# A change to a kernel

A Trainium2 kernel in Tile for eight cores. Each change is traced through the code before it is run; then its result is given, and at the end why.

## The inputs

From the reference program:

~~~python
D_MODEL = 1024
BATCH = 1
SEQ = 256
DEPTH = 2
GRID_W = 64
CTX_LEN = 256
EPS = 1e-6
ROPE_THETA = 10000.0
Q_BLOCK = 128
N_MOD = 6
CHUNK = 128
A_GROUPS = 4
A_WIDTH = 512
A_HEAD = A_WIDTH // A_GROUPS
B_WIDTH = 512
POOL_WINDOWS = (2, 4, 8, 16)
B_GROUP = B_WIDTH // len(POOL_WINDOWS)
AB_IN = 2 * A_WIDTH + B_WIDTH
AB_OUT = A_WIDTH + B_WIDTH
HEAD_DIM = 64
C_HEADS = 8
C_KV_HEADS = 2
C_Q = C_HEADS * HEAD_DIM
C_KV = C_KV_HEADS * HEAD_DIM
D_HEADS = 8
D_NOPE = 64
D_ROPE = 32
D_V = 64
Q_RANK = 384
KV_RANK = 256
OFF_KC = C_Q
OFF_VC = OFF_KC + C_KV
OFF_CQ = OFF_VC + C_KV
OFF_CKV = OFF_CQ + Q_RANK
OFF_KR = OFF_CKV + KV_RANK
CD_IN = OFF_KR + D_ROPE
CD_OUT = C_HEADS * HEAD_DIM + D_HEADS * D_V
D_FF = 2816
N_EXPERTS = 8
TOP_K = 2
D_FF_EXPERT = 2816
kernel_name = "hybrid_diffusion_prefix_trunk"
_drawn_inputs = setup_float32
def setup_float32(seed: int = 0) -> dict:
    key = jax.random.key(0)
    ks = iter(jax.random.split(key, 32))
    n_even = (DEPTH + 1) // 2
    n_odd = DEPTH // 2
    D = D_MODEL
    def nrm(shape, scale):
        return scale * jax.random.normal(next(ks), shape, jnp.float32)
    def gain(shape):
        return 1.0 + 0.1 * jax.random.normal(next(ks), shape, jnp.float32)
    return {
        "x": nrm((BATCH, SEQ, D), 1.0),
        "c": nrm((BATCH, D), 1.0),
        "ctx": nrm((BATCH, CTX_LEN, D), 1.0),
        "c_ctx": nrm((D,), 1.0),
        "ada_w": nrm((DEPTH, D, N_MOD * D), D ** -0.5),
        "ada_b": nrm((DEPTH, N_MOD * D), 0.02),
        "ab_w_in": nrm((n_even, D, AB_IN), D ** -0.5),
        "a_v_gain": gain((n_even, A_WIDTH)),
        "a_w_s": nrm((n_even, A_GROUPS, CHUNK, CHUNK), CHUNK ** -0.5),
        "a_b_s": gain((n_even, A_GROUPS, CHUNK)),
        "b_w_pool": nrm((n_even, len(POOL_WINDOWS), B_GROUP, B_GROUP), B_GROUP ** -0.5),
        "b_scale": gain((n_even, B_WIDTH)),
        "ab_w_out": nrm((n_even, AB_OUT, D), AB_OUT ** -0.5),
        "ffn_w_gate": nrm((n_even, D, D_FF), D ** -0.5),
        "ffn_w_up": nrm((n_even, D, D_FF), D ** -0.5),
        "ffn_w_down": nrm((n_even, D_FF, D), D_FF ** -0.5),
        "cd_w_in": nrm((n_odd, D, CD_IN), D ** -0.5),
        "c_q_gain": gain((n_odd, HEAD_DIM)),
        "c_k_gain": gain((n_odd, HEAD_DIM)),
        "d_cq_gain": gain((n_odd, Q_RANK)),
        "d_ckv_gain": gain((n_odd, KV_RANK)),
        "d_w_uq": nrm((n_odd, Q_RANK, D_HEADS * (D_NOPE + D_ROPE)), Q_RANK ** -0.5),
        "d_w_ukv": nrm((n_odd, KV_RANK, D_HEADS * (D_NOPE + D_V)), KV_RANK ** -0.5),
        "cd_w_out": nrm((n_odd, CD_OUT, D), CD_OUT ** -0.5),
        "moe_router": nrm((n_odd, D, N_EXPERTS), D ** -0.5),
        "moe_w_gate": nrm((n_odd, N_EXPERTS, D, D_FF_EXPERT), D ** -0.5),
        "moe_w_up": nrm((n_odd, N_EXPERTS, D, D_FF_EXPERT), D ** -0.5),
        "moe_w_down": nrm((n_odd, N_EXPERTS, D_FF_EXPERT, D), D_FF_EXPERT ** -0.5),
        "final_gain": gain((D,)),
    }
def setup_float32(seed=0):
    import zlib
    import numpy as np
    out = dict(_drawn_inputs(seed))
    spreads = {}
    factors = {'c_q_gain': 8.0, 'c_k_gain': 7.016, 'd_cq_gain': 3.794}
    for name, (base, spread) in spreads.items():
        noise = np.random.default_rng([zlib.crc32(name.encode()), seed]).standard_normal(out[name].shape)
        drawn = base * np.exp(spread * noise) if base else spread * noise
        out[name] = __import__('jax').numpy.asarray(drawn.astype(out[name].dtype))
    for name, factor in factors.items():
        out[name] = (out[name] * factor).astype(out[name].dtype)
    return out
def setup_inputs():
    return {k: jnp.asarray(v).astype(jnp.bfloat16) for k, v in setup_float32(0).items()}
~~~

## The kernel

This version passes the check below. Parts that the changes do not touch are left out, as marked.

~~~python
import numpy as np
import concourse.bass as bass
from concourse import mybir
BF = mybir.dt.bfloat16
F32 = mybir.dt.float32
H = mybir.dt.float16
I32 = mybir.dt.int32
ACT = mybir.ActivationFunctionType
OP = mybir.AluOpType
AX = mybir.AxisListType
G = [list(range(8))]
A8 = ("core_a", "core_b", "hbm")
EPS = 1e-6
NE = 8
FS = 352
MT = [(0, 128), (128, 128), (256, 96)]
MX = [0, 128, 224]
def input_shard_spec():
    return {
        "ada_w": (None, None, A8),
        "ada_b": (None, A8),
        "a_w_s": (None, None, ("core_b", "hbm"), None),
# ... lines 23 to 45 left out
def _rope(rot):
    ax = rot // 2
    t = np.arange(256)
    inv = 10000.0 ** (-np.arange(0, ax, 2, dtype=np.float32) / ax)
    ang = np.concatenate([(t // 64)[:, None] * inv, (t % 64)[:, None] * inv], -1).astype(np.float32)
    return np.cos(ang), np.sin(ang)
# ... lines 52 to 64 left out
def kernel(tc, ins, outs):
    nc = tc.nc
    V, S, T, P = nc.vector, nc.scalar, nc.tensor, nc.gpsimd
# ... lines 68 to 72 left out
    def sbpool(name, **kw):
        p = tc.sbuf_pool(name=name, bufs=1, **kw)
        es.append(p)
        return p.__enter__()
# ... lines 77 to 79 left out
    def phase(name):
        if cur[0] is not pers:
            es.pop().__exit__(None, None, None)
        cur[0] = sbpool(name, reuse_waits="tile") if name else pers
    psp = tc.psum_pool(name="ps", bufs=8)
    pp = psp.__enter__()
    def bank(dt=F32):
        return pp.tile([128, 512 if dt == F32 else 1024], dt, name="bank", tag="bank")
    PERS = set("cm zero iota1 iotaf eps dum xc s16a s16b vrow rtb gqk rtr ident triu onesD ones1 ct cth sil silf vec mine0 mine1 mt0 mt1 mods0 mods1 "
               "sc1_0 sc2_0 sc1_1 sc2_1 xT tmp sq hN rb h2 h1 rtf hb hm lg top nv0 ex".split())
    nrs = [0]
    def table(f, src=None):
        return S.activation(dum[:], eps[0:1, 0:1] if src is None else src, f, bias=eps[0:1, 0:1], scale=0.0)
    def rsq(dst, src, after=None):
        nrs[0] += 1
        t = at(list(dst.shape), F32, f"rsq{nrs[0]}")
        i = S.activation(t[:], src, ACT.Sqrt, bias=eps[0:dst.shape[0], 0:1])
        if after is not None:
            tc.add_manual_dep(i.ins, after.ins.name, NOSYNC, reason="table order")
        V.reciprocal(dst, t[:])
    def wt(shape, off, name, dt=BF):
        return wp.tile(shape, dt, name=name, tag=name, offset=off)
    def at(shape, dt, name, **kw):
        return (pers if name in PERS else cur[0]).tile(shape, dt, name=name, tag=name, **kw)
# ... lines 104 to 111 left out
    NOSYNC = mybir.DependencyInfo(mybir.DependencyClass.NoSync, mybir.DependencyReason.DATA)
    SYNC = mybir.DependencyInfo(mybir.DependencyClass.Sync, mybir.DependencyReason.DATA)
    gate = [None]
    depth = [2]
    def ldw(out, in_):
        i = ld(out=out, in_=in_)
        if gate[0] is not None:
            tc.add_manual_dep(i.ins, gate[0].ins.name, SYNC, reason="bulk load behind the exchange")
        if len(bulk) >= depth[0]:
            tc.add_manual_dep(i.ins, bulk[-depth[0]].ins.name, SYNC, reason="bulk load depth")
        bulk.append(i)
    def lds(out, in_):
        i = ld(out=out, in_=in_)
        tc.add_manual_dep(i.ins, bulk[-1].ins.name, NOSYNC, reason="small load behind the bulk load")
    xd, cd_ = ins["x"], ins["ctx"]
    vrow = at([96, 128], BF, "vrow")
    def lds2(out, in_):
        lds(out, in_)
    la = nc.scalar.dma_start
    GU = 11328
    DN = 6144
# ... lines 133 to 143 left out
    def kp(src):
        return src.rearrange("(k p) n -> p k n", p=128)
# ... lines 146 to 150 left out
    def rows(p):
        return nc.s_assert_within(32 * p - 8 + 8 * ((7 - p) // 7) - 8 * (p // 7), 0, 208), nc.s_assert_within(128 * (p // 4), 0, 128)
    def own(p):
        return nc.s_assert_within(8 - 8 * ((7 - p) // 7) + 8 * (p // 7), 0, 16)
    def vload(a, b, src, q=nc.sync.dma_start):
        q(out=vrow[a:b, :], in_=src.rearrange("(k p) -> k p", p=128))
# ... lines 157 to 165 left out
    for q, p, src, tt in chunks:
        q(out=tt[:], in_=src[0, bass.ds(rows(p)[1], 128), :])
    ldw(out=w_ada0[:, 4:8, :], in_=kp(ada[0, 512:1024, :]))
    for v, (q, p, src, tt) in enumerate(chunks):
        q(out=th[48 * v:48 * v + 48, :], in_=src[0, bass.ds(rows(p)[0], 48), :])
    win = ins["ab_w_in"]
    def ld_in(i):
        for h in range(2):
            ldw(out=w_in[i][:, 4 * h:4 * h + 4, :], in_=kp(win[0, 512 * h:512 * h + 512, 512 * i:512 * i + 512]))
    w_gu = [wt([128, 16 * FS], e * GU, f"w_gu{e}") for e in range(NE)]
    w_dn = [wt([128, 3, 1024], 8 * GU + e * DN, f"w_dn{e}") for e in range(NE)]
    def ld_down(dst, src):
        ldw(out=dst[:, 0:2, :], in_=src[0:256, :].rearrange("(m p) n -> p m n", p=128))
        ldw(out=dst[0:96, 2, :], in_=src[256:352, :])
    def ld_gu(es_, parts=(0, 1)):
        for e in es_:
            for a in parts:
                nm = ("moe_w_gate", "moe_w_up")[a]
                ldw(out=w_gu[e][:, 8 * FS * a:8 * FS * a + 8 * FS].rearrange("p (k n) -> p k n", k=8), in_=kp(ins[nm][0, e]))
    ld_in(1)
    idh = cm[:, 0:128]
    ident = at([128, 128], BF, "ident")
    V.tensor_copy(ident[:], cm[:, 0:128])
    triu = at([128, 128], BF, "triu")
    onesD = at([128, 128], BF, "onesD")
    V.memset(onesD[:], 1.0 / 1024)
    zero = at([128, 128], BF, "zero")
    V.memset(zero[:], 0.0)
    ones1 = at([128, 128], BF, "ones1")
    V.memset(ones1[:], 1.0)
    iota1 = at([128, 256], BF, "iota1")
    P.iota(iota1[:], [[1, 256]], base=1, channel_multiplier=0, allow_small_or_imprecise_dtypes=True)
    iotaf = at([128, 512], H, "iotaf")
    P.iota(iotaf[:], [[1, 512]], base=1, channel_multiplier=0, allow_small_or_imprecise_dtypes=True)
    vt_ps = bank(BF)
    T.transpose(vt_ps[:, 0:16], vrow[0:16, :], ident[0:16, 0:16])
# ... lines 202 to 205 left out
    table(ACT.Sqrt, cth[0:1, 0:1])
    V.tensor_scalar(cth[:], cth[:], 0.5, 0.5, OP.mult, OP.add)
    V.tensor_mul(ct[:], ct[:], cth[:])
    sil = at([128, 8, 4], BF, "sil")
# ... lines 210 to 219 left out
    def warm(n, after, bk_=None):
        ps = bank() if bk_ is None else bk_
        for i in range(n):
            m_ = T.matmul(ps[:], zero[:], iotaf[:], start=True, stop=True)
            tc.add_manual_dep(m_.ins, after.ins.name, SYNC, reason="clock keep-alive")
    mis = []
    def ada_mods(l, w):
        ps = bank()
        pv = ps[:, 0:24].rearrange("p (i v) -> p i v", v=4)
        T.matmul(ps[:, 0:24], zero[:], iotaf[:, 0:24], start=True, stop=False, skip_group_check=True)
        for k in range(8):
            for i in range(6):
                T.matmul(pv[:, i, :], w[:, k, 128 * i:128 * i + 128], sil[:, k, :], start=False, stop=(k == 7), skip_group_check=True)
        m = at([128, 6, 2], F32, f"mine{l}")
        t = at([128, 6, 2], F32, f"mt{l}")
        vb = vec[:, 16 + 6 * l:22 + 6 * l].unsqueeze(2).to_broadcast([128, 6, 2])
        V.tensor_add(t[:], pv[:, :, 2:4], vb)
        mi = V.tensor_add(m[:], pv[:, :, 0:2], t[:])
# ... lines 238 to 240 left out
        M = every[:].rearrange("p r (i v) -> p (r i) v", v=2)
# ... lines 242 to 246 left out
    def xchg(out, in_, src=None, **kw):
        with tc.collective(replica_groups=G, shared_outs=[out], sems=1) as cc:
            (recv,) = cc.sems
            inc = cc.remote_dma_broadcast_einops(out, in_, remote_sem=recv, **kw)
            gate[0] = src or cc.last_trigger
            cc.wait_inc(recv, inc, acquire=[out])
    def xchg2(outs_, ins_, src=None, **kw):
        with tc.collective(replica_groups=G, shared_outs=[o[:] for o in outs_], sems=2) as cc:
            incs = [cc.remote_dma_broadcast_einops(o[:], i, remote_sem=r, **kw) for o, i, r in zip(outs_, ins_, cc.sems)]
            gate[0] = src or cc.last_trigger
            for o, r, n in zip(outs_, cc.sems, incs):
                cc.wait_inc(r, n, acquire=[o[:]])
    def gather(out, in_, pat, src=None, **kw):
        xchg(out, in_, src, repeat=pat, **kw)
    def a2a(out, in_, src=None, pat="R p S f -> S p R f"):
        xchg(out, in_, src, rearrange=pat)
# ... lines 263 to 266 left out
    def msq(i):
        t, n = tiles[i]
        return S.activation(junk[0:n, :], t[0:n, :], ACT.Square, scale=1.0 / 32, accum_out=ms[0:n, i:i + 1])
# ... lines 270 to 280 left out
    pt = at([96, 4, 64], H, "pt")
    lds(pt[:], c_pool[bass.ds(pid, 1), :, :, :].rearrange("a p g t -> (a p) g t"))
    bsb = at([128, 4, 32], BF, "bsb")
    lds(bsb[:], ins["a_b_s"][0:1].flatten().partition_broadcast(128).rearrange("a (g p) -> a g p", g=4))
# ... lines 285 to 294 left out
    def token_t(i):
# ... lines 296 to 298 left out
        tc.add_manual_dep(ti.ins, mis[0].ins.name, NOSYNC, reason="modulation vectors first")
        pst = bank(H)
        pv = pst[:].rearrange("p (k t) -> p k t", k=8)
        for k in range(8):
            T.transpose(pv[:, k, 0:n], tn[0:n, 128 * k:128 * k + 128], idh[0:n, 0:n])
        if i:
            S.copy(out=hCH[i][:], in_=pv[:, :, 0:n])
        else:
            V.tensor_copy(hCH[i][:], pv[:, :, 0:n])
# ... lines 308 to 318 left out
    V.tensor_copy(xT[:].rearrange("p k (v t) -> p k v t", v=2),
                  pv[:, :, 0:96].rearrange("p k (v t) -> p k v t", v=2)[:, :, :, bass.ds(own(nc.vector.partition_id()), 32)])
    hH = hCH[2][:].rearrange("p k (v t) -> p k v t", v=2)
    def mod1(ap, k, v, eng):
        sc, sh = m0["sc1"][:, k, v:v + 1], m0["sh1"][:, k, v:v + 1]
        if eng == 2:
            P.tensor_scalar(ap, ap, sc, sh, OP.mult, OP.add)
        elif eng:
            S.activation(ap, ap, ACT.Identity, bias=sh, scale=sc)
        else:
            V.tensor_scalar(ap, ap, sc, sh, OP.mult, OP.add)
    for v in range(2):
        for k in range(8):
# ... lines 332 to 346 left out
    for g in range(4):
        for k in range(8):
            T.matmul(pu[:, g, :], w_in[0][:, k, 128 * g:128 * g + 128], hH[:, k, :, bass.ds(oT_, 32)], start=(k == 0), stop=(k == 7), skip_group_check=True)
    ug = at([128, 4, 64], F32, "ug")
    ugi = S.activation(ug[:], pu, ACT.Gelu)
# ... lines 352 to 364 left out
    zb = at([96, 512], H, "zb")
    S.copy(out=zb[:], in_=psz[0:96, :])
    cat = at([128, 8, 64], H, "cat")
    psp_ = bank()
    ppv = psp_[:, 0:256].rearrange("p (g t) -> p g t", g=4)
    for g in range(4):
        T.matmul(ppv[:, g, :], zb[:, 128 * g:128 * g + 128], pt[:, g, :], start=True, stop=True, skip_group_check=True)
    pool_t = at([128, 4, 64], H, "pool_t")
    S.copy(out=pool_t[:], in_=ppv)
    wsv = at([128, 2, 4, 32], H, "wsv")
    for v in range(2):
# ... lines 376 to 378 left out
    for g in range(4):
        for v in range(2):
            T.matmul(psv[:, g, v, :], vg[v][:, 128 * g:128 * g + 128], wsv[:, v, g, :], start=True, stop=True, skip_group_check=True)
    sb = at([128, 4, 2, 32], F32, "sb")
    for g in range(4):
        V.scalar_tensor_tensor(sb[:, g], psv[:, g], vgain[:, g:g + 1], bsb[:, g, :].unsqueeze(1).to_broadcast([128, 2, 32]), OP.mult, OP.add)
    V.tensor_mul(cat[:, 0:4, :], sb[:].rearrange("p g v t -> p g (v t)"), ug[:])
    psy = bank()
    pyv = psy[:, 0:256].rearrange("p (g t) -> p g t", g=4)
    for g in range(4):
        T.matmul(pyv[:, g, :], wpl[:, g, :], pool_t[:, g, :], start=True, stop=True, skip_group_check=True)
    V.tensor_mul(cat[:, 4:8, :], pyv, bscale.unsqueeze(2).to_broadcast([128, 4, 64]))
    tmp = at([128, 8, 64], F32, "tmp")
    def vb(a):
        return a.unsqueeze(3).to_broadcast([128, 8, 2, 32])
    def v4(a):
        return a.rearrange("p k (v t) -> p k v t", v=2)
# ... lines 396 to 400 left out
    def resid(pss_, g, n=64, sc=None, st=None, np_=4, out=None, sh=None, wm=(0, 0)):
        st = bank() if st is None else st
        w = 8 // np_
        def bc(a, q):
            if n == 64:
                return a[:, q, :].unsqueeze(3).to_broadcast([128, q.stop - q.start, 2, 32])
            return a[:, q, 0:1].to_broadcast([128, q.stop - q.start, 32])
        def v4(a, q):
            return a[:, q, 0:n].rearrange("p k (v t) -> p k v t", v=2) if n == 64 else a[:, q, 0:n]
# ... lines 410 to 422 left out
        for h in (0, 4):
            q = slice(h, h + 4)
            last[0] = V.tensor_mul(hN[:, q, 0:n], xc[:, q, 0:n], rb[:, 0:n].unsqueeze(1).to_broadcast([128, 4, n]))
            if sh is not None:
                last[0] = V.tensor_add(v4(hN if out is None else out, q), v4(hN, q), bc(sh, q))
    pm2 = [bank(), bank()]
    for b_ in pm2:
        T.matmul(b_[:, 0:256], zero[:], iotaf[:, 0:256], start=True, stop=False, skip_group_check=True)
    for kh in (0, 4):
        for j in range(8):
            for k in range(kh, kh + 4):
                T.matmul(pm2[j // 4][:, 64 * (j % 4):64 * (j % 4) + 64], w_out[:, k, 128 * j:128 * j + 128], cat[:, k, :], start=False, stop=(k == 7), skip_group_check=True)
    h2 = at([128, 8, 64], H, "h2")
    resid(pm2, m0["g1"], 64, m0["sc2"], out=h2, sh=m0["sh2"], wm=(0, 9))
    table(ACT.Silu, rb[0:1, 0:1])
    warm(4, last[0])
    phase("ph_ffn")
# ... lines 440 to 449 left out
    rtb = at([64, 192], F32, "rtb")
    lds(rtb[:], c_rope[bass.ds(pid, 1), :, :].rearrange("a p t -> (a p) t"))
    gqk = at([64, 4, 64], BF, "gqk")
    for i, nm in enumerate(("c_q_gain", "c_k_gain")):
        g = ins[nm][0:1, :].flatten().partition_broadcast(64)
        lds(gqk[:, 2 * i, :], g)
        lds(gqk[:, 2 * i + 1, 0:32], g[:, 32:64])
# ... lines 457 to 462 left out
    for m, (o, n) in enumerate(MT):
        pg, pu_ = bank(), bank()
        for w, ps in ((w_fg, pg), (w_fu, pu_)):
            for k in range(8):
                T.matmul(ps[0:n, :], w[:, k, o:o + n], H2v[k // 4][:, :, k % 4, :], start=(k == 0), stop=(k == 7))
        S.activation(sg[0:n, :], pg[0:n, :], ACT.Silu)
        V.tensor_mul(fact[0:n, m, :], sg[0:n, :], pu_[0:n, :])
    table(ACT.Sqrt, fact[0:1, 2, 0:1])
# ... lines 471 to 474 left out
    for hf in range(2):
        for j in range(4 * hf, 4 * hf + 4):
# ... lines 477 to 480 left out
            if j % 2:
                pi = S.copy(out=part[hf][:, :, j % 4, :], in_=src)
            else:
                V.tensor_copy(part[hf][:, :, j % 4, :], src)
# ... lines 485 to 489 left out
    for hf in range(2):
        ps = bank()
        for r in range(8):
            T.matmul(ps[:, 0:256], idh, fr[hf][:, r, :], start=(r == 0), stop=(r == 7))
        psf.append(ps)
        if hf == 0:
# ... lines 496 to 498 left out
    for h0, hn, gi in ((0, 8, 0), (8, 2, 2)):
        for z in range(2):
            P.tensor_mul(tabs[:, z, h0:h0 + hn, :], rtb[:, 64 * z:64 * z + 64].unsqueeze(1).to_broadcast([64, hn, 64]),
                         gqk[:, gi + z, :].unsqueeze(1).to_broadcast([64, hn, 64]))
    vr3 = bank(BF)
    T.transpose(vr3[:, 0:13], vrow[64:77, :], ident[64:77, 64:77])
# ... lines 505 to 509 left out
    tc.add_manual_dep(ci.ins, last[0].ins.name, NOSYNC, reason="late load")
# ... lines 511 to 527 left out
    S.activation(cn[:, 384:640], zA[:, 0:256], ACT.Copy, scale=st1[:, 11:12])
    S.copy(out=krs[:], in_=zA[:, 256:288])
    zn = at([64, 10, 64], H, "zn")
    sqr = at([64, 10, 64], H, "sqr")
    qi = [None]
    def qk_norm(z, a, b):
        qi[0] = S.activation(sqz[:, a:b, :], z, ACT.Square, scale=0.125)
        V.tensor_reduce(st1[:, a:b], sqz[:, a:b], AX.X, OP.add)
        rsq(st1[:, a:b], st1[:, a:b])
        V.tensor_mul(zn[:, a:b], z, st1[:, a:b].unsqueeze(2).to_broadcast([64, b - a, 64]))
        V.tensor_mul(sqr[:, a:b, 0:32], zn[:, a:b, 32:64], tabs[:, 1, a:b, 0:32])
        V.tensor_mul(sqr[:, a:b, 32:64], zn[:, a:b, 0:32], tabs[:, 1, a:b, 32:64])
        V.tensor_mul(zn[:, a:b], zn[:, a:b], tabs[:, 0, a:b])
    qk_norm(zC[:, 0:128].rearrange("p (h d) -> p h d", d=64), 8, 10)
    P.tensor_add(pk[:, :, 64:128].rearrange("p (a b) d -> p a b d", a=2), zn[:, 8:10].unsqueeze(2).to_broadcast([64, 2, 4, 64]),
                 sqr[:, 8:10].unsqueeze(2).to_broadcast([64, 2, 4, 64]))
    pst = bank(H)
    pv = pst[:].rearrange("p (k t) -> p k t", k=16)
    for k in range(5):
        T.transpose(pv[:, k, :], cn[:, 128 * k:128 * k + 128], idh[0:64, 0:64])
    for k in range(4, 8):
        T.matmul(zD, h1[:, k, :], w_cd[:, k, 0:512], start=False, stop=(k == 7))
    cnT = at([128, 5, 64], H, "cnT")
    V.tensor_mul(cnT[:], pv[:, 0:5, :], vec[:, 48:53].unsqueeze(2).to_broadcast([128, 5, 64]))
    qd = []
    for a in range(2):
# ... lines 554 to 566 left out
    P.tensor_mul(krr[:, 1, :], krs[:], rtb[:, 128:160])
    P.tensor_add(pk[:, :, 352:384], krr[:, 0:1, :].to_broadcast([64, 8, 32]), krr[:, 1:2, :].to_broadcast([64, 8, 32]))
    qk_norm(zD.rearrange("p (h d) -> p h d", d=64), 0, 8)
    ai = V.tensor_add(pk[:, :, 0:64], zn[:, 0:8], sqr[:, 0:8])
    ci = S.copy(out=pk[:, :, 128:192].rearrange("p (a b) d -> p a b d", a=2),
           in_=zC[:, 128:256].rearrange("p (a d) -> p a d", a=2).unsqueeze(2).to_broadcast([64, 2, 4, 64]))
    tc.add_manual_dep(ci.ins, qi[0].ins.name, NOSYNC, reason="norms first")
    qr = at([64, 8, 2, 32], F32, "qr")
    qs = at([64, 8, 32], F32, "qs")
    def rt(a, b):
        return rtb[:, a:b].unsqueeze(1).to_broadcast([64, 8, b - a])
    for a in range(2):
        q4 = slice(4 * a, 4 * a + 4)
        S.copy(out=qs[:, q4], in_=qd[a][:, :, 64:96])
        S.copy(out=pk[:, q4, 192:256], in_=qd[a][:, :, 0:64])
    P.tensor_mul(qr[:, :, 0, 0:16], qs[:, :, 16:32], rt(160, 176))
    P.tensor_mul(qr[:, :, 0, 16:32], qs[:, :, 0:16], rt(176, 192))
    P.tensor_mul(qr[:, :, 1, :], qs[:], rt(128, 160))
    ri_ = V.tensor_add(pk[:, :, 256:288], qr[:, :, 0, :], qr[:, :, 1, :])
    tc.add_manual_dep(ri_.ins, ai.ins.name, NOSYNC, reason="last on the path")
    for a in range(2):
        q4 = slice(4 * a, 4 * a + 4)
        S.copy(out=pk[:, q4, 384:448], in_=kvp[a][:, :, 64:128])
        pi = S.copy(out=pk[:, q4, 288:352], in_=kvp[a][:, :, 0:64])
    rk = at([64, 8, 448], H, "rk")
    ti = table(ACT.Exp, pk[0:1, 7, 288:289])
# ... lines 593 to 601 left out
    for r in range(8):
        T.transpose(pq[:, 64 * r:64 * r + 64], rk[:, r, 0:128], idh[0:64, 0:64])
    qT = [at([64, 256], H, "qT0"), at([96, 256], H, "qT1")]
    kT = [at([64, 512], H, "kT0"), at([96, 512], H, "kT1")]
    V.tensor_copy(qT[0][:].rearrange("p (r t) -> p r t", r=8), pq[0:64, 0:512].rearrange("p (r t) -> p r t", r=8)[:, :, 0:32])
    S.copy(out=kT[0][:], in_=pq[64:128, 0:512])
    pq, pk_ = bank(H), bank(H)
    for r in range(8):
        T.transpose(pq[0:96, 32 * r:32 * r + 32], rk[0:32, r, 192:288], idh[0:32, 0:32])
    for r in range(8):
        T.transpose(pk_[0:96, 64 * r:64 * r + 64], rk[:, r, 288:384], idh[0:64, 0:64])
    V.tensor_copy(qT[1][:], pq[0:96, 0:256])
    S.copy(out=kT[1][:], in_=pk_[0:96, 0:512])
    oT = at([128, 8, 32], H, "oT")
    mx = at([128, 4], F32, "mx")
# ... lines 617 to 621 left out
    def score(c):
        i, b = c // 2, c % 2
        sc = (64, 96)[i] ** -0.5
        ps = bank()
        T.matmul(ps[:], qT[i][:, 128 * b:128 * b + 128], kT[i][:], start=True, stop=True)
        scs.append(ps)
        r_ = V.tensor_reduce(mx[:, c:c + 1], ps[:], AX.X, OP.max)
        if prev[0] is not None:
            tc.add_manual_dep(r_.ins, prev[0].ins.name, NOSYNC, reason="softmax order")
        m_ = prev[0] = V.tensor_scalar_mul(mx[:, c:c + 1], mx[:, c:c + 1], -sc)
        e_ = S.activation(pr[c][:], ps[:], ACT.Exp, bias=mx[:, c:c + 1], scale=sc, accum_out=sm[:, c:c + 1])
        return e_, m_
# ... lines 634 to 638 left out
    for c in range(4):
# ... lines 640 to 643 left out
        for r in range(4):
            T.transpose(pt_[:, 128 * r:128 * r + 128], pr[c][:, 128 * r:128 * r + 128], idh)
        if b:
            S.copy(out=prT[c][:].rearrange("p r q -> p (r q)"), in_=pt_[:, 0:512])
        else:
            V.tensor_copy(prT[c][:].rearrange("p r q -> p (r q)"), pt_[:, 0:512])
        for r in range(4):
            T.matmul(pso[64 * i:64 * i + 64, 128 * b:128 * b + 128], v2[:, r, 64 * i:64 * i + 64], prT[c][:, r, :], start=(r == 0), stop=(r == 3), skip_group_check=True)
        if b:
            oi = V.tensor_copy(oT[64 * i:64 * i + 64].rearrange("p r t -> p (r t)"), pso[64 * i:64 * i + 64, 0:256])
# ... lines 654 to 659 left out
    for j in range(8):
        for r in range(8):
            T.matmul(pm2[j // 4][:, 32 * (j % 4):32 * (j % 4) + 32], w_co[:, r, 128 * j:128 * j + 128], ro[:, r, :], start=(r == 0), stop=(r == 7), skip_group_check=True)
    resid(pm2, m1["g1"], 32, m1["sc2"], sh=m1["sh2"])
    table(ACT.Exp, rb[0:1, 0:1])
    psl = bank()
    for k in range(8):
        T.matmul(psl[0:32, 0:8], hN[:, k, 0:32], rtf[:, k, :], start=(k == 0), stop=(k == 7))
    hb = at([128, 8, 32], H, "hb")
    S.copy(out=hb[:], in_=hN[:, :, 0:32])
    pst = bank(H)
    for k in range(8):
        T.transpose(pst[0:32, 128 * k:128 * k + 128], hb[:, k, :], idh)
    hm = at([32, 1032], H, "hm")
    S.copy(out=hm[:, 0:512], in_=pst[0:32, 0:512])
    S.copy(out=hm[:, 512:1024], in_=pst[0:32, 512:1024])
    lg = at([32, 8], F32, "lg")
    V.tensor_copy(lg[:], psl[0:32, 0:8])
    top = at([32, 8], F32, "top")
    V.max(top[:], lg[:])
    nv0 = at([32, 2], F32, "nv0")
    V.tensor_scalar_mul(nv0[:, 0:1], top[:, 0:1], -1.0)
    ex = at([32, 8], F32, "ex")
    S.activation(ex[:], lg[:], ACT.Exp, bias=nv0[:, 0:1])
    V.scalar_tensor_tensor(lg[:], lg[:], top[:, 1:2], ex[:], OP.is_ge, OP.mult)
    V.tensor_reduce(nv0[:, 1:2], lg[:], AX.X, OP.add)
    V.reciprocal(nv0[:, 1:2], nv0[:, 1:2])
    hi = V.tensor_scalar_mul(hm[:, 1024:1032], lg[:], nv0[:, 1:2])
    table(ACT.Silu, hm[0:1, 1024:1025])
    phase("ph_moe")
    hall = at([128, 2, 1032], H, "hall")
    gather(hall[:], hm[:], "R (p b) f -> S (R p) b f", sizes={"b": 2}, src=hi)
    depth[0] = 4
    def ld_dn(e):
        src = ins["moe_w_down"][0, e]
        ldw(out=w_dn[e][:, 0:2, :], in_=src[0:256, :].rearrange("(m p) n -> p m n", p=128))
        ldw(out=w_dn[e][:, 2, :], in_=src[224:352, :])
    for e in range(2):
        ld_dn(e)
    ld_gu([6])
    for e in range(2, 4):
        ld_dn(e)
    ld_gu([7])
    for e in range(4, 8):
        ld_dn(e)
    psp.__exit__(None, None, None)
    with tc.psum_pool(name="mps", bufs=1) as mp:
        bk = [mp.tile([128, 512], F32, name=f"bk{i}", tag=f"bk{i}") for i in range(8)]
        def half(i):
            return bk[i][:].rearrange("p (a n) -> p a n", a=2)
        for i in (2, 3):
            V.memset(bk[i][:], 0.0)
        for i in (4, 5, 6, 7):
            T.matmul(bk[i][:], zero[:], iotaf[:], start=True, stop=True)
        mk = at([128, 2, 8], BF, "mk")
        V.tensor_scalar(mk[:], hall[:, :, 1024:1032], 0.0, None, OP.is_gt)
        rkp = bk[0][:, 0:24].rearrange("p (a e) -> p a e", a=3)
        T.matmul(rkp[:, 2, :], ones1[:], mk[:, 0, :], start=True, stop=False, skip_group_check=True)
        T.matmul(rkp[:, 2, :], ones1[:], mk[:, 1, :], start=False, stop=True, skip_group_check=True)
        T.matmul(rkp[:, 0, :], triu[:], mk[:, 0, :], start=True, stop=True, skip_group_check=True)
        T.matmul(rkp[:, 1, :], ones1[:], mk[:, 0, :], start=True, stop=False, skip_group_check=True)
        T.matmul(rkp[:, 1, :], triu[:], mk[:, 1, :], start=False, stop=True, skip_group_check=True)
        ri = at([1, 16], I32, "ri")
        V.tensor_scalar(ri[:, 0:8], rkp[0:1, 2, :], 1.0, 256.0, OP.max, OP.min)
        r1 = at([128, 2, 8], F32, "r1")
        V.scalar_tensor_tensor(r1[:], rkp[:, 0:2, :], 1.0, mk[:], OP.add, OP.mult)
        cnt = at([128, 8], F32, "cnt")
        cnti = V.tensor_copy(cnt[:], rkp[:, 2, :])
        smt = at([128, 4, 256], H, "smt")
        yc = [at([128, 2, 768], H, f"yc{i}") for i in range(4)]
        sub = tc.sbuf_pool(name="sub1", bufs=1, reuse_waits="tile")
        cur[0] = sub.__enter__()
        pe_t = [at([128, 2, 256], BF, f"pe{e}") for e in range(4)]
        def onehot(e):
            for b in range(2):
                V.tensor_scalar(pe_t[e % 4][:, b, :], iota1[:], r1[:, b, e:e + 1], None, OP.is_equal)
        onehot(0)
        gt = at([128, 2, 8], F32, "gt")
        mkf = at([128, 2, 8], F32, "mkf")
        cum = at([128, 9], F32, "cum")
        V.memset(cum[:, 0:1], 0.0)
        one8 = at([128, 8], F32, "one8")
        V.memset(one8[:], 1.0)
        V.tensor_tensor_scan(cum[:, 1:9], one8[:], cnt[:], 0.0, OP.mult, OP.add)
        V.tensor_scalar_min(ri[:, 8:16], cum[0:1, 0:8], 512.0)
        onehot(1)
        why = "the counts are clamped to 1..256 and the starts to 0..512 just before the load"
        def vals(eng, a, b, hi):
            return nc.values_load_multi_w_load_instructions(ri[0:1, a:b], engines=[eng], min_val=1 if a == 0 else 0, max_val=hi,
                                                            skip_runtime_bounds_check_because=why)[1]
        ET = mybir.EngineType
        regs = {}
        for nm, eng, et in (("pe", T, ET.PE), ("act", S, ET.Activation), ("dve", V, ET.DVE)):
            ns = vals(et, 0, 8, 256)
            for h in (0, 4):
                pat = [[(1, v)] if nm == "pe" else [(1, v), (256, 2)] for v in ns[h:h + 4]]
                for z in range(0, 4, 4 if nm == "pe" else 2):
                    w = 4 if nm == "pe" else 2
                    eng.move_shape([eng.shape_register(h + z + q) for q in range(w)], pat[z:z + w])
            regs[nm] = [eng.shape_register(q) for q in range(8)]
        ost = vals(ET.DVE, 8, 16, 512) + vals(ET.Activation, 8, 16, 512)
        hg = [at([128, 8, 256], BF, f"hg{i}") for i in range(2)]
        fa = at([128, NE, 3, 256], BF, "fa")
        def gather_mm(e, j):
            pb = half(j % 2)
            for a in range(2):
                k = 2 * j + a
                for b in range(2):
                    T.matmul(pb[:, a, :].shape_from_register(regs["pe"][e]), hall[:, b, 128 * k:128 * k + 128],
                             pe_t[e % 4][:, b, :].shape_from_register(regs["pe"][e]), start=(b == 0), stop=(b == 1), skip_group_check=True)
            dst = hg[e % 2][:, 2 * j:2 * j + 2, :]
            if j % 2 == 0:
                S.activation(dst.shape_from_register(regs["act"][e]), pb.shape_from_register(regs["act"][e]), ACT.Copy)
            else:
                V.tensor_scalar(dst.shape_from_register(regs["dve"][e]), pb.shape_from_register(regs["dve"][e]), 1.0, None, OP.mult)
        sgm = [at([128, 256], F32, f"sgm{i}") for i in range(2)]
        def gu_mm(e, m):
            o = MX[m]
            pb = half(4 + m)
            for a in range(2):
                for k in range(8):
                    T.matmul(pb[:, a, :].shape_from_register(regs["pe"][e]), w_gu[e][:, (8 * a + k) * FS + o:(8 * a + k) * FS + o + 128],
                             hg[e % 2][:, k, :].shape_from_register(regs["pe"][e]), start=(k == 0), stop=(k == 7), skip_group_check=True)
            s_ = sgm[m % 2]
            S.activation(s_[:], pb[:, 0, :], ACT.Silu)
            V.tensor_mul(fa[:, e, m, :], s_[:], pb[:, 1, :])
            if m == 2:
                V.memset(fa[0:32, e, 2, :], 0.0)
        nd = [0]
        def down_mm(e, i):
            pb = half((2, 3, 7)[nd[0] % 3])
            nd[0] += 1
            for a in range(2):
                j = 2 * i + a
                for m in range(3):
                    T.matmul(pb[:, a, :].shape_from_register(regs["pe"][e]), w_dn[e][:, m, 128 * j:128 * j + 128],
                             fa[:, e, m, :].shape_from_register(regs["pe"][e]), start=(m == 0), stop=(m == 2), skip_group_check=True)
            dst = yc[i][:, :, bass.ds(ost[8 * (i % 2) + e], 256)]
            if i % 2:
                S.copy(out=dst, in_=pb)
            else:
                V.tensor_copy(dst, pb)
        cp = at([128, 2, 8], F32, "cp")
        chi = at([128, 2, 4], F32, "chi")
        scm = at([128, 2, 512], H, "scm")
        scl = at([128, 512], H, "scl")
        for j in range(4):
            gather_mm(0, j)
        P.tensor_copy(gt[:], hall[:, :, 1024:1032])
        P.tensor_copy(mkf[:], mk[:])
        P.tensor_tensor(cp[:], r1[:], cum[:, 0:8].unsqueeze(1).to_broadcast([128, 2, 8]), OP.add)
        P.tensor_mul(cp[:], cp[:], mkf[:])
        for e in range(NE):
            if e + 2 < NE:
                onehot(e + 2)
            if e == 1:
                V.tensor_reduce(chi[:, :, 0:1], cp[:], AX.X, OP.max)
                V.tensor_reduce(chi[:, :, 1:2], cp[:], AX.X, OP.add)
                V.tensor_reduce(chi[:, :, 3:4], gt[:], AX.X, OP.add)
                P.tensor_sub(chi[:, :, 1:2], chi[:, :, 1:2], chi[:, :, 0:1])
                V.tensor_tensor(cp[:], cp[:], chi[:, :, 0:1].to_broadcast([128, 2, 8]), OP.is_equal)
                P.tensor_mul(cp[:], cp[:], gt[:])
            if e == 2:
                V.tensor_reduce(chi[:, :, 2:3], cp[:], AX.X, OP.add)
                P.tensor_sub(chi[:, :, 3:4], chi[:, :, 3:4], chi[:, :, 2:3])
                for b in range(2):
                    P.tensor_scalar(scm[:, b, :], iotaf[:], chi[:, b, 0:1], chi[:, b, 2:3], OP.is_equal, OP.mult)
                    P.tensor_scalar(scl[:], iotaf[:], chi[:, b, 1:2], chi[:, b, 3:4], OP.is_equal, OP.mult)
                    P.tensor_add(scm[:, b, :], scm[:, b, :], scl[:])
            more = e + 1 < NE
            gu_mm(e, 0)
            if more:
                gather_mm(e + 1, 0)
                gather_mm(e + 1, 1)
            gu_mm(e, 1)
            if e:
                down_mm(e - 1, 0)
                down_mm(e - 1, 1)
            gu_mm(e, 2)
            if more:
                gather_mm(e + 1, 2)
                gather_mm(e + 1, 3)
            if e:
                down_mm(e - 1, 2)
                down_mm(e - 1, 3)
            if e == NE - 1:
                b7 = bk[0][:].bitcast(H).rearrange("p (s t) -> p s t", s=4)
                for s in range(4):
                    for b in range(2):
                        T.transpose(b7[:, s, 128 * b:128 * b + 128], scm[:, b, 128 * s:128 * s + 128], idh)
                S.copy(out=smt[:], in_=b7)
        ys = [wt([128, 4, 512], 2 * GU + 4096 * h, f"ys{h}", H) for h in range(2)]
        part2 = [wt([128, 8, 4, 32], 2 * GU + 8192 + 2048 * h, f"part2{h}", H) for h in range(2)]
        yr = [wt([128, 8, 128], 4 * GU + 2048 * h, f"yr{h}", H) for h in range(2)]
        def slots(hf, s, bi):
            pb = bk[bi][:].bitcast(H)[:, 512 * (s % 2):512 * (s % 2) + 512]
            for j in range(4):
                T.transpose(pb[:, 128 * j:128 * j + 128], yc[2 * hf + j // 2][:, j % 2, 128 * s:128 * s + 128], idh)
            if s % 2:
                S.copy(out=ys[hf][:, s, :], in_=pb)
            else:
                V.tensor_copy(ys[hf][:, s, :], pb)
        def scat(hf, j):
            return bk[(4, 5, 6, 1)[j]][:, 256 * hf:256 * hf + 256]
        def scatter(hf, ss):
            for j in range(4):
                for s in ss:
                    T.matmul(scat(hf, j), ys[hf][:, s, 128 * j:128 * j + 128], smt[:, s, :], start=False, stop=(s == 3), skip_group_check=True)
        for j in range(4):
            T.matmul(bk[(4, 5, 6, 1)[j]][:], zero[:], iotaf[:], start=True, stop=False, skip_group_check=True)
        for hf in range(2):
            slots(hf, 0, 0)
            slots(hf, 1, 0)
        for i in range(4):
            down_mm(NE - 1, i)
        for hf in range(2):
            scatter(hf, (0, 1))
        for hf in range(2):
            slots(hf, 2, (2, 7)[hf])
            slots(hf, 3, (2, 7)[hf])
            scatter(hf, (2, 3))
            for j in range(4):
                src = scat(hf, j).rearrange("p (b s t) -> p s t b", b=2, s=8)
                dst = part2[hf][:, :, j, :].rearrange("p s (t b) -> p s t b", b=2)
                if j % 2:
                    S.copy(out=dst, in_=src)
                else:
                    pi = V.tensor_copy(dst, src)
        xchg2(yr, [p[:].rearrange("p s j t -> p s (j t)") for p in part2], rearrange="R p S f -> S p R f")
        warm(5, pi, bk[3])
        for hf in range(2):
            for r in range(8):
                T.matmul(bk[(0, 2)[hf]][:, 0:128], idh, yr[hf][:, r, :], start=(r == 0), stop=(r == 7))
        table(ACT.Sqrt, part2[1][0:1, 0, 3, 0:1])
        resid([bk[0], bk[2]], m1["g2"], 32, fgain.unsqueeze(2), bk[7], np_=2)
        hmo = [at([32, 512], BF, f"hmo{h}") for h in range(2)]
        oall = [wt([32, 8, 512], 8192 * h, f"oall{h}") for h in range(2)]
        for hf in range(2):
            pb = bk[3 + hf][:]
            S.copy(out=hb[:, 4 * hf:4 * hf + 4, :], in_=hN[:, 4 * hf:4 * hf + 4, 0:32])
            pb = pb.bitcast(H)
            for k in range(4):
                T.transpose(pb[0:32, 128 * k:128 * k + 128], hb[:, 4 * hf + k, :], idh)
            if hf:
                V.tensor_copy(hmo[hf][:], pb[0:32, 0:512])
            else:
                S.copy(out=hmo[hf][:], in_=pb[0:32, 0:512])
        xchg2(oall, [h[:] for h in hmo], repeat="R p f -> S p R f")
        for hf, q in enumerate((nc.sync, nc.scalar)):
            q.dma_start(out=outs[0][0, :, 512 * hf:512 * hf + 512].rearrange("(r p) f -> p r f", r=8), in_=oall[hf][:])
        sub.__exit__(None, None, None)
    for p in reversed(es):
        p.__exit__(None, None, None)
~~~

## The check

Each version is built for the chip and then run in the instruction-level simulator with its race detector on. The run must end, and the outputs must be finite and agree with the reference within bounds. A version can fail by a data race, a semaphore race, a deadlock, NaN or inf, wrong values, a read of memory that it has not written, or a refusal by the build. The simulator fills memory that was never written with NaN and refuses most reads of bytes that still belong to an earlier tile. Tile gives a tile its slot at its first write; tiles of one tag take their slots in the order in which the code first writes them, while other ready work may be reordered; a deadlock over slots is found when the kernel is built.

## Change 1, to the kernel above

~~~diff
--- before.py
+++ after.py
@@ -707,8 +707,10 @@
         bk = [mp.tile([128, 512], F32, name=f"bk{i}", tag=f"bk{i}") for i in range(8)]
         def half(i):
             return bk[i][:].rearrange("p (a n) -> p a n", a=2)
+        sgm = [at([128, 256], F32, f"sgm{i}") for i in range(2)]
         for i in (2, 3):
             V.memset(bk[i][:], 0.0)
+            P.memset(sgm[i - 2][:], 0.0)
         for i in (4, 5, 6, 7):
             T.matmul(bk[i][:], zero[:], iotaf[:], start=True, stop=True)
         mk = at([128, 2, 8], BF, "mk")
@@ -730,9 +732,12 @@
         sub = tc.sbuf_pool(name="sub1", bufs=1, reuse_waits="tile")
         cur[0] = sub.__enter__()
         pe_t = [at([128, 2, 256], BF, f"pe{e}") for e in range(4)]
+        mul = [None]
         def onehot(e):
             for b in range(2):
-                V.tensor_scalar(pe_t[e % 4][:, b, :], iota1[:], r1[:, b, e:e + 1], None, OP.is_equal)
+                i = V.tensor_scalar(pe_t[e % 4][:, b, :], iota1[:], r1[:, b, e:e + 1], None, OP.is_equal)
+                if mul[0] is not None:
+                    tc.add_manual_dep(i.ins, mul[0].ins.name, NOSYNC, reason="after the product")
         onehot(0)
         gt = at([128, 2, 8], F32, "gt")
         mkf = at([128, 2, 8], F32, "mkf")
@@ -757,6 +762,10 @@
                     w = 4 if nm == "pe" else 2
                     eng.move_shape([eng.shape_register(h + z + q) for q in range(w)], pat[z:z + w])
             regs[nm] = [eng.shape_register(q) for q in range(8)]
+            if nm == "act":
+                for h in (0, 4):
+                    eng.move_shape([eng.shape_register(8 + h + q) for q in range(4)], [[(1, v)] for v in ns[h:h + 4]])
+                regs["act1"] = [eng.shape_register(8 + q) for q in range(8)]
         ost = vals(ET.DVE, 8, 16, 512) + vals(ET.Activation, 8, 16, 512)
         hg = [at([128, 8, 256], BF, f"hg{i}") for i in range(2)]
         fa = at([128, NE, 3, 256], BF, "fa")
@@ -768,11 +777,10 @@
                     T.matmul(pb[:, a, :].shape_from_register(regs["pe"][e]), hall[:, b, 128 * k:128 * k + 128],
                              pe_t[e % 4][:, b, :].shape_from_register(regs["pe"][e]), start=(b == 0), stop=(b == 1), skip_group_check=True)
             dst = hg[e % 2][:, 2 * j:2 * j + 2, :]
-            if j % 2 == 0:
+            if j < 3:
                 S.activation(dst.shape_from_register(regs["act"][e]), pb.shape_from_register(regs["act"][e]), ACT.Copy)
             else:
                 V.tensor_scalar(dst.shape_from_register(regs["dve"][e]), pb.shape_from_register(regs["dve"][e]), 1.0, None, OP.mult)
-        sgm = [at([128, 256], F32, f"sgm{i}") for i in range(2)]
         def gu_mm(e, m):
             o = MX[m]
             pb = half(4 + m)
@@ -781,10 +789,10 @@
                     T.matmul(pb[:, a, :].shape_from_register(regs["pe"][e]), w_gu[e][:, (8 * a + k) * FS + o:(8 * a + k) * FS + o + 128],
                              hg[e % 2][:, k, :].shape_from_register(regs["pe"][e]), start=(k == 0), stop=(k == 7), skip_group_check=True)
             s_ = sgm[m % 2]
-            S.activation(s_[:], pb[:, 0, :], ACT.Silu)
-            V.tensor_mul(fa[:, e, m, :], s_[:], pb[:, 1, :])
+            S.activation(s_[:].shape_from_register(regs["act1"][e]), pb[:, 0, :].shape_from_register(regs["act1"][e]), ACT.Silu)
+            mul[0] = V.tensor_mul(fa[:, e, m, :], s_[:], pb[:, 1, :])
             if m == 2:
-                V.memset(fa[0:32, e, 2, :], 0.0)
+                P.memset(fa[0:32, e, 2, :], 0.0)
         nd = [0]
         def down_mm(e, i):
             pb = half((2, 3, 7)[nd[0] % 3])
@@ -794,8 +802,8 @@
                 for m in range(3):
                     T.matmul(pb[:, a, :].shape_from_register(regs["pe"][e]), w_dn[e][:, m, 128 * j:128 * j + 128],
                              fa[:, e, m, :].shape_from_register(regs["pe"][e]), start=(m == 0), stop=(m == 2), skip_group_check=True)
-            dst = yc[i][:, :, bass.ds(ost[8 * (i % 2) + e], 256)]
-            if i % 2:
+            dst = yc[i][:, :, bass.ds(ost[8 * (i > 0) + e], 256)]
+            if i:
                 S.copy(out=dst, in_=pb)
             else:
                 V.tensor_copy(dst, pb)
@@ -809,45 +817,53 @@
         P.tensor_copy(mkf[:], mk[:])
         P.tensor_tensor(cp[:], r1[:], cum[:, 0:8].unsqueeze(1).to_broadcast([128, 2, 8]), OP.add)
         P.tensor_mul(cp[:], cp[:], mkf[:])
-        for e in range(NE):
-            if e + 2 < NE:
-                onehot(e + 2)
+        def scatter_matrix(e):
+            def after(i):
+                tc.add_manual_dep(i.ins, mul[0].ins.name, NOSYNC, reason="after the product")
             if e == 1:
-                V.tensor_reduce(chi[:, :, 0:1], cp[:], AX.X, OP.max)
-                V.tensor_reduce(chi[:, :, 1:2], cp[:], AX.X, OP.add)
-                V.tensor_reduce(chi[:, :, 3:4], gt[:], AX.X, OP.add)
+                after(V.tensor_reduce(chi[:, :, 0:1], cp[:], AX.X, OP.max))
+                after(V.tensor_reduce(chi[:, :, 1:2], cp[:], AX.X, OP.add))
+                after(V.tensor_reduce(chi[:, :, 3:4], gt[:], AX.X, OP.add))
                 P.tensor_sub(chi[:, :, 1:2], chi[:, :, 1:2], chi[:, :, 0:1])
-                V.tensor_tensor(cp[:], cp[:], chi[:, :, 0:1].to_broadcast([128, 2, 8]), OP.is_equal)
+                after(V.tensor_tensor(cp[:], cp[:], chi[:, :, 0:1].to_broadcast([128, 2, 8]), OP.is_equal))
                 P.tensor_mul(cp[:], cp[:], gt[:])
             if e == 2:
-                V.tensor_reduce(chi[:, :, 2:3], cp[:], AX.X, OP.add)
+                after(V.tensor_reduce(chi[:, :, 2:3], cp[:], AX.X, OP.add))
                 P.tensor_sub(chi[:, :, 3:4], chi[:, :, 3:4], chi[:, :, 2:3])
-                for b in range(2):
-                    P.tensor_scalar(scm[:, b, :], iotaf[:], chi[:, b, 0:1], chi[:, b, 2:3], OP.is_equal, OP.mult)
-                    P.tensor_scalar(scl[:], iotaf[:], chi[:, b, 1:2], chi[:, b, 3:4], OP.is_equal, OP.mult)
-                    P.tensor_add(scm[:, b, :], scm[:, b, :], scl[:])
+            b = (e - 2) % 2
+            if e in (2, 3):
+                P.tensor_scalar(scm[:, b, :], iotaf[:], chi[:, b, 0:1], chi[:, b, 2:3], OP.is_equal, OP.mult)
+            if e in (4, 5):
+                P.tensor_scalar(scl[:], iotaf[:], chi[:, b, 1:2], chi[:, b, 3:4], OP.is_equal, OP.mult)
+                P.tensor_add(scm[:, b, :], scm[:, b, :], scl[:])
+        for e in range(NE):
             more = e + 1 < NE
-            gu_mm(e, 0)
+            gu_mm(e, 2)
+            if e == NE - 1:
+                b7 = bk[0][:].bitcast(H).rearrange("p (s t) -> p s t", s=4)
+                for s in range(4):
+                    for b in range(2):
+                        T.transpose(b7[:, s, 128 * b:128 * b + 128], scm[:, b, 128 * s:128 * s + 128], idh)
+                S.copy(out=smt[:, 0:2], in_=b7[:, 0:2])
+                V.tensor_copy(smt[:, 2:4], b7[:, 2:4])
+            if e >= 1:
+                scatter_matrix(e)
             if more:
                 gather_mm(e + 1, 0)
                 gather_mm(e + 1, 1)
-            gu_mm(e, 1)
+            gu_mm(e, 0)
             if e:
                 down_mm(e - 1, 0)
                 down_mm(e - 1, 1)
-            gu_mm(e, 2)
+            gu_mm(e, 1)
+            if e + 2 < NE:
+                onehot(e + 2)
             if more:
                 gather_mm(e + 1, 2)
                 gather_mm(e + 1, 3)
             if e:
                 down_mm(e - 1, 2)
                 down_mm(e - 1, 3)
-            if e == NE - 1:
-                b7 = bk[0][:].bitcast(H).rearrange("p (s t) -> p s t", s=4)
-                for s in range(4):
-                    for b in range(2):
-                        T.transpose(b7[:, s, 128 * b:128 * b + 128], scm[:, b, 128 * s:128 * s + 128], idh)
-                S.copy(out=smt[:], in_=b7)
         ys = [wt([128, 4, 512], 2 * GU + 4096 * h, f"ys{h}", H) for h in range(2)]
         part2 = [wt([128, 8, 4, 32], 2 * GU + 8192 + 2048 * h, f"part2{h}", H) for h in range(2)]
         yr = [wt([128, 8, 128], 4 * GU + 2048 * h, f"yr{h}", H) for h in range(2)]
@@ -865,13 +881,13 @@
             for j in range(4):
                 for s in ss:
                     T.matmul(scat(hf, j), ys[hf][:, s, 128 * j:128 * j + 128], smt[:, s, :], start=False, stop=(s == 3), skip_group_check=True)
-        for j in range(4):
-            T.matmul(bk[(4, 5, 6, 1)[j]][:], zero[:], iotaf[:], start=True, stop=False, skip_group_check=True)
         for hf in range(2):
             slots(hf, 0, 0)
             slots(hf, 1, 0)
         for i in range(4):
             down_mm(NE - 1, i)
+        for j in range(4):
+            T.matmul(bk[(4, 5, 6, 1)[j]][:], zero[:], iotaf[:], start=True, stop=False, skip_group_check=True)
         for hf in range(2):
             scatter(hf, (0, 1))
         for hf in range(2):
~~~

### Trace

1. The diff, in order.
 - `sgm` moves ahead of `sub1`, so `at` places it in `ph_moe`. `P.memset` zeroes both tiles.
 - `mul` is added. `onehot` gains a NOSYNC edge to the last product.
 - ScalarE gets shape registers 8 to 15 as `regs["act1"]`.
 - `gather_mm` sends j = 0, 1, 2 to ScalarE and j = 3 to VectorE.
 - `gu_mm` bounds the Silu by `act1`, and the zeroing of `fa[0:32, e, 2, :]` moves to GpSimd.
 - `down_mm` evacuates i = 1, 2, 3 on ScalarE.
 - The scatter matrix work becomes `scatter_matrix(e)`, spread over e = 1 to 5. The `gu_mm` order becomes 2, 0, 1. `onehot(e + 2)` comes later. The `scm` transposes move forward, and their evacuation is split.
 - The four zeroing matmuls on banks 4, 5, 6, 1 move behind the last `down_mm`.

2. `sgm` placement. When the list is built, `cur[0]` is the pool made by `phase("ph_moe")`. `sub1` opens later and closes before that pool. The size is 2 x 1024 bytes per partition in either place, so the growth is nil. GpSimd writes SBUF here, which is legal. Its PSUM neighbour, the memset of `bk[i]`, stays on VectorE.

3. Does the shortened Silu leave unread-before-written bytes? For e = 0 and a count of, say, 60, ScalarE writes `sgm[0][:, 0:60]` and `V.tensor_mul` reads all 256 columns. Columns 60 to 255 hold the GpSimd zero. `pb[:, 1, :]` is full width too: banks 4, 5, 6 were filled by `T.matmul(bk[i][:], zero[:], iotaf[:], start=True, stop=True)`, so its tail is zero at first. At a later e with a smaller count the tails hold an earlier finite Silu and finite sums. A product of two finite stale values goes to `fa[:, e, m, n:256]`. `down_mm` reads `fa` through `regs["pe"][e]`, the same count n, so the tail never reaches a sum. Values close.

4. Order on `sgm`. With m = 2, 0, 1, `sgm[m % 2]` gives tiles 0, 0, 1. The m = 0 Silu must wait for the m = 2 product on VectorE, and the dependency tracking over tile accesses provides that. The first Silu waits for the GpSimd memset, so the product is behind both. No pair is left unordered.

5. Registers. `ns` for ScalarE holds eight counts. The old loop moves two 2-D patterns per call, four pairs in all. The new one moves four patterns `[(1, v)]`, again four pairs, as TensorE already does. Indices 8+0+q and 8+4+q cover 8 to 15, and `regs["act1"]` lists exactly those. Does ScalarE have sixteen shape registers? The printed kernel uses only eight, and the Trainium skill does not say. This stays an open risk for the build. The operand form is familiar: `pb[:, 0, :]` and `s_[:]` each have one free dim of step 1, matching `(1, v)`.

6. `gather_mm`. For j = 1 ScalarE now uses the two-dim pattern `[(1, v), (256, 2)]` on `half(1)` and on `hg[:, 2:4, :]`. The row step in both is 256, and both operands pass the ScalarE registers. j = 3 keeps the VectorE ones. Bank 1 is thus evacuated by ScalarE at j = 1 and VectorE at j = 3, with TensorE writes between, and each pair of engines on the bank is serialized.

7. `onehot` by hand. Before the loop `pe_t[0]` and `pe_t[1]` are written. In trip 0, gathers for expert 1 read `pe_t[1]`; `onehot(2)` is traced after `gu_mm(0, 1)`. In trip 1, gathers for expert 2 read `pe_t[2]`, already written. In trip 5 `onehot(7)` writes `pe_t[3]`, whose last readers were the expert 3 gathers in trip 2. The edge points to an earlier product on the same engine, so no cycle can form. The first two calls see `mul[0]` as None.

8. GpSimd memset in `gu_mm`. The product writes all of `fa[:, e, 2, :]` first, then rows 0 to 31 are zeroed. Those are weight columns 224 to 255, doubled by `MX[2] = 224`. The two engines write overlapping bytes, so the later waits for the earlier. The TensorE read in `down_mm(e)` comes in the next trip and depends on the zeroing. GpSimd is free to reach it: its earlier work in the queue waits only on `hall`, `mk`, `r1`, `cum` and the previous products.

9. `down_mm` registers. `ost` has the VectorE values at 0 to 7 and the ScalarE values at 8 to 15. `8 * (i > 0) + e` gives 0+e for i = 0 and 8+e for i = 1, 2, 3, matching the `if i:` branch. For `yc[2]` successive experts overlap at the start offset: expert e's tail must be overwritten by e+1. Both are ScalarE copies of the same tile, traced in order, and the dependency tracking over tile accesses keeps that order. The largest end is 512 + 256 = 768, the tile width. Bank rotation (2, 3, 7) is unchanged.

10. `scatter_matrix`. e = 1 forms max, sum and gate sum, subtracts, and makes `cp` the gate at the maximum. e = 2 fills `chi[..., 2]` and reduces `chi[..., 3]`. Then b = 0, 1 for e = 2, 3 write `scm[:, b]`, and b = 0, 1 for e = 4, 5 build `scl` and add it. So `scm[:, 0]` is complete at e = 4 and `scm[:, 1]` at e = 5. At e = 1, b is 1 but no branch uses it. `scl` is used twice on GpSimd over the same partitions, so each Q7 core meets only its own data. `mul[0]` is set by `gu_mm(e, 2)` before every `after` call.

11. Trip 7. Eight transposes of `scm` go to bank 0. Its last content, gather j = 2 of expert 7, was read by ScalarE in trip 6, and the transposes wait for that. Four slices of 256 fp16 values are 2048 bytes, one bank. Then ScalarE reads `b7[:, 0:2]` and VectorE `b7[:, 2:4]`. Both reads are in bank 0 on the same quadrants, where simultaneous reads would raise a collision. They are two engines on one tile's bank, which the bank tracker serializes even for disjoint columns. `smt` gets all four slices before `scatter`, and `slots(hf, 0, 0)` waits for both readers.

12. Zeroing matmuls. Banks 4, 5, 6 are last read by the trip 7 products, and bank 1 by the gather j = 3 copy of trip 6. The intervening `slots` use bank 0 and `down_mm` uses 2, 3, 7. Each start matmul clears and writes all 512 columns before the first `scatter`, whose matmuls all have `start=False`. Later `slots` take banks 2 and 7, so no other start touches an open group. A bank's two halves share that one clear, so neither half wipes the other.

13. Slots and cycles. `hg[(e + 1) % 2]` is overwritten in trip e after its last reader, `gu_mm(e - 1, 1)`, in trip e-1. Every TensorE wait points to work traced earlier, so no loop over buffers appears.

14. Weighing. Steps 3, 4, 7, 9, 11 and 12 close against printed lines. The riskiest new access is the full-width product over a partly written `sgm`, closed by `P.memset(sgm[i - 2][:], 0.0)` and the count-bounded read of `fa`. What remains is the unseen limit on ScalarE shape registers, which would be a refusal by the build. The forecast is that the version will pass.

Verdict before the run: it passes the check (chance of passing: 82 in 100).

### Result

The version passed the check.

## Why change 1 passed

A near version read memory that it had not written, or went out of bounds:

~~~text
concourse.bass_interp.WorkerFailure: Worker process crashed during simulation: 1 (exit code 1), 2 (exit code 1), 3 (exit code 1), 4 (exit code 1), 5 (exit code 1), 6 (exit code 1), 7 (exit code 1), 8 (exit code 1)
Worker 1 raised RuntimeError: Attempt to read data for sbuf tensor sgm0_1723 (id: 175) accessed memory that's partially uninitialized
(The other workers' errors are in this exception's `raised`, and on stderr.)
~~~

From that version to this one:

~~~diff
--- before.py
+++ after.py
@@ -708,6 +708,8 @@
         def half(i):
             return bk[i][:].rearrange("p (a n) -> p a n", a=2)
+        sgm = [at([128, 256], F32, f"sgm{i}") for i in range(2)]
         for i in (2, 3):
             V.memset(bk[i][:], 0.0)
+            P.memset(sgm[i - 2][:], 0.0)
         for i in (4, 5, 6, 7):
             T.matmul(bk[i][:], zero[:], iotaf[:], start=True, stop=True)
@@ -780,5 +782,4 @@
             else:
                 V.tensor_scalar(dst.shape_from_register(regs["dve"][e]), pb.shape_from_register(regs["dve"][e]), 1.0, None, OP.mult)
-        sgm = [at([128, 256], F32, f"sgm{i}") for i in range(2)]
         def gu_mm(e, m):
             o = MX[m]
~~~

The place where this could most easily have broken is the Silu in `gu_mm`. It now writes `s_[:].shape_from_register(regs["act1"][e])`, so only as many columns as the expert's count. The product still reads all 256 columns: `mul[0] = V.tensor_mul(fa[:, e, m, :], s_[:], pb[:, 1, :])`.

The first product of trip 0 is `gu_mm(0, 2)`, which uses `sgm[2 % 2]`, that is `sgm0`. With a count below 256 its tail would never have been written. The near version stopped there: its message names `sgm0` and says "partially uninitialized". The message does not name the instruction, but the product is the only one in the printed code that reads `sgm0`.

The differing lines create `sgm` beside the banks, add `P.memset(sgm[i - 2][:], 0.0)` in that loop, and drop the later definition. After them the tail holds 0.0, or later an older finite Silu. The PSUM operand's tail is covered by the full-width zero matmuls into banks 4, 5 and 6.

The stale product columns stay in the tail of `fa`. `down_mm` reads `fa` through `regs["pe"][e]`, which holds the same count, so they reach no sum. The deciding rule, that a read of never-written memory is refused, comes from the check and the message.

The trace in hindsight. The forecast was right, and for the right cause: step 3, with step 4's tile assignment, decided it. Two statements in step 8 are false.
- "comes in the next trip": for e = 7 there is no next trip. `down_mm(NE - 1, i)` runs after the loop.
- "waits only on `hall`, `mk`, `r1`, `cum` and the previous products": from trip 2 on, earlier GpSimd work such as `P.tensor_sub(chi[:, :, 1:2], chi[:, :, 1:2], chi[:, :, 0:1])` also waits for VectorE reductions.

Neither changes the finding. The pass settles step 5's doubt for the build and simulator: shape registers 8 to 15 on ScalarE are accepted. Behaviour on a chip is not run. No step needed a left-out line.

To carry over. When a write is narrowed to a register-held count, check every reader that still takes the full width: its tail needs an earlier write, and whatever it derives from that tail must stay outside the count-bounded reads that follow.
